# A change to a kernel

A Trainium2 kernel in Tile. Each change is traced through the code before it is run; then its result is given, and at the end why.

## The inputs

From the reference program:

~~~python
D_MODEL = 2048
BATCH = 1
SEQ = 512
DEPTH = 1
D_MIX = D_MODEL
D_FF = 4 * D_MODEL
CONV_W = 4
CHUNK = 64
EPS = 1e-6
ROPE_BASE = 10000.0
RWKV_LN_EPS = 64e-5
GDN_HEADS = 4
GDN_DK = D_MIX // 16
GDN_DV = D_MIX // 16
GDN_QK = GDN_HEADS * GDN_DK
GDN_V = GDN_HEADS * GDN_DV
GDN_PW = 2 * GDN_QK + 2 * GDN_V + 2 * GDN_HEADS
RET_HEADS = 4
RET_DV = D_MIX // 16
RET_DK = RET_DV // 2
RET_QK = RET_HEADS * RET_DK
RET_V = RET_HEADS * RET_DV
RET_PW = 2 * RET_QK + 2 * RET_V
M2_HEADS = 8
M2_HEADDIM = D_MIX // 32
M2_GROUPS = 2
M2_STATE = 128
M2_W = M2_HEADS * M2_HEADDIM
M2_BC = M2_GROUPS * M2_STATE
M2_PW = 2 * M2_W + 2 * M2_BC + M2_HEADS
RW_HEADS = 8
RW_N = D_MIX // 32
RW_W = RW_HEADS * RW_N
RW_W_LORA = 32
RW_A_LORA = 32
RW_G_LORA = 96
RW_PW = 3 * RW_W + RW_W_LORA + RW_A_LORA + RW_G_LORA
P_TOTAL = GDN_PW + RET_PW + M2_PW + RW_PW
kernel_name = 'hybrid_parallel_heads_block'
_first_inputs = setup_inputs
_narrow_inputs = setup_inputs
~~~

The reference program's inputs, by name, type and shape:

~~~text
x: float32 [1, 512, 2048]
norm1_w: float32 [1, 2048]
w_in: float32 [1, 2048, 6832]
gdn_conv_w: float32 [1, 4, 1536]
gdn_a_log: float32 [1, 4]
gdn_dt_bias: float32 [1, 4]
gdn_norm_w: float32 [1, 128]
ret_norm_w: float32 [1, 512]
m2_conv_w: float32 [1, 4, 1024]
m2_conv_b: float32 [1, 1024]
m2_a_log: float32 [1, 8]
m2_dt_bias: float32 [1, 8]
m2_d: float32 [1, 8]
m2_norm_w: float32 [1, 512]
rw_mu: float32 [1, 1696]
rw_w0: float32 [1, 512]
rw_w_up: float32 [1, 32, 512]
rw_a0: float32 [1, 512]
rw_a_up: float32 [1, 32, 512]
rw_g_up: float32 [1, 96, 512]
rw_k_k: float32 [1, 512]
rw_k_a: float32 [1, 512]
rw_r_k: float32 [1, 8, 64]
rw_ln_w: float32 [1, 512]
rw_ln_b: float32 [1, 512]
w_out: float32 [1, 2048, 2048]
norm2_w: float32 [1, 2048]
w_ffn_up: float32 [1, 2048, 8192]
w_ffn_down: float32 [1, 8192, 2048]
final_norm_w: float32 [2048]
~~~

## The kernel

This version passes the check below. Parts that the changes do not touch are left out, as marked.

~~~python
import math
from contextlib import ExitStack
import numpy as np
import concourse.bass as bass
import concourse.tile as tile
from concourse import mybir
from concourse._compat import with_exitstack
F32 = mybir.dt.float32
F32R = mybir.dt.float32r
AF = mybir.ActivationFunctionType
ALU = mybir.AluOpType
AX = mybir.AxisListType
PSUM = bass.MemoryType.PSUM
T = 512
D = 2048
DFF = 8192
EPS = 1e-6
RW_EPS = 64e-5
DECAY_C = 0.5 * math.exp(-0.5)
GDN0, RET0, M20, RW0 = 0, 2056, 3592, 5136
ORDER = [("D", 0), ("A", 0), ("D", 1), ("A", 1), ("D", 2), ("A", 2), ("D", 3), ("A", 3),
         ("C", 0), ("C", 1), ("B", 0), ("B", 1)]
QUANTUM = 4
# ... lines 24 to 40 left out
BLOCKS = _blocks()
PART = "--" + "".join(k * {"D": 3, "A": 4, "C": 6, "B": 6}[k] for k, _ in ORDER)
NBLK = len(BLOCKS)
_P = {}
_np = 0
for _n, _w in [("mu0", 1), ("mu1", 1), ("mu", 12), ("gconv", 48), ("mconv", 32), ("mconvb", 8),
               ("w0", 4), ("a0", 4), ("kk", 4), ("ka", 4), ("rk", 4), ("lnw", 4), ("lnb", 4),
               ("gnw", 1), ("rnw", 4), ("mnw", 4), ("alog", 12), ("dtb", 12), ("md", 8)]:
    _P[_n] = (_np, _w)
    _np += _w
NPAR = _np
_C = {}
# ... lines 53 to 59 left out
NCON = _nc
_L = ["reset", "dmask", "cos", "sin"]
# ... lines 62 to 64 left out
    def put(n, a):
        if n in _L:
            wide[_L.index(n)] = a
            return
        o, w = _C[n]
        c[:, o:o + w] = np.broadcast_to(a, (128, w)) if np.ndim(a) < 2 else a
# ... lines 71 to 84 left out
    def level(r, n, b):
        cc = np.arange(n)[None, :]
        return (r // (2 * b) == cc // (2 * b)) & (r % (2 * b) >= b) & (cc % (2 * b) < b)
# ... lines 88 to 107 left out
def _params(x):
    c = np.zeros((128, NPAR), np.float32)
    def put(n, a, k=0):
        o, _ = _P[n]
        a = np.asarray(a)
        if a.ndim == 1:
            a = a[:, None]
        c[:a.shape[0], o + k:o + k + a.shape[1]] = a
    mu = x["rw_mu"][0]
    put("mu0", np.concatenate([mu[1600:1696], mu[1568:1600]]))
    put("mu1", mu[1536:1568])
    put("mu", mu[:1536].reshape(12, 128).T)
    put("gconv", x["gdn_conv_w"][0].reshape(4, 12, 128).transpose(2, 1, 0).reshape(128, 48))
    put("mconv", x["m2_conv_w"][0].reshape(4, 8, 128).transpose(2, 1, 0).reshape(128, 32))
    put("mconvb", x["m2_conv_b"][0].reshape(8, 128).T)
    for n, k in [("w0", "rw_w0"), ("a0", "rw_a0"), ("kk", "rw_k_k"), ("ka", "rw_k_a"), ("rk", "rw_r_k"),
                 ("lnw", "rw_ln_w"), ("lnb", "rw_ln_b"), ("rnw", "ret_norm_w"), ("mnw", "m2_norm_w")]:
        put(n, x[k][0].reshape(4, 128).T)
    put("gnw", x["gdn_norm_w"][0])
    put("alog", np.broadcast_to(np.concatenate([x["gdn_a_log"][0], x["m2_a_log"][0]]), (128, 12)))
    put("dtb", np.broadcast_to(np.concatenate([x["gdn_dt_bias"][0], x["m2_dt_bias"][0]]), (128, 12)))
    put("md", np.broadcast_to(x["m2_d"][0], (128, 8)))
    return c
def _arrays(x):
# ... lines 132 to 148 left out
    return {
# ... lines 150 to 155 left out
        "lora": lora,
        "params": _params(x),
        "consts": _consts()[0],
        "wide": _consts()[1],
# ... lines 160 to 163 left out
def tile_trunk(ctx: ExitStack, tc: tile.TileContext, ins, out, dbg=None, parts="DACBOF"):
    nc = tc.nc
    V, A, PE, G = nc.vector, nc.scalar, nc.tensor, nc.gpsimd
    pool = lambda name, bufs, **kw: ctx.enter_context(tc.tile_pool(name=name, bufs=bufs, **kw))
    cp = pool("c", 1)
    pa = pool("a", 8)
    pw = pool("w", 3)
    pd = pool("d", 1, space=bass.MemoryType.DRAM)
    mix = ExitStack()
    ps = mix.enter_context(tc.tile_pool(name="s", bufs=1))
    pp = pool("pp", 2, space=PSUM)
    pm = pool("pm", 6, space=PSUM)
    NS, NM = 26, 6
    S = lambda n="s", dt=F32: ps.tile([128, 512], dt, tag="s", name=n, bufs=NS)
    M = lambda n="m": ps.tile([128, 1024], F32, tag="m", name=n, bufs=NM)
    BK = lambda n="bk": pm.tile([128, 512], F32, tag="bk", name=n)
    small = lambda n, w: ps.tile([128, w], F32, tag=f"q{w}", name=n, bufs=6)
    E128 = lambda n: ps.tile([128, 128], F32, tag="e", name=n, bufs=8)
    E8 = lambda n: E128(n).rearrange("p (c j) -> p c j", c=8)
    def keep_o(m, o):
        o_tiles[m] = pd.tile([128, 512], F32, tag=f"o{m}", name=f"o{m}")
        nc.sync.dma_start(o_tiles[m], o)
        debug(f"o{m}", o)
    con = cp.tile([128, NCON], F32, name="con")
    par = cp.tile([128, NPAR], F32, name="par")
    wide = {}
    def C(n, a=0, w=None):
        if n in _L:
            if n not in wide:
                wide[n] = S(n)
                nc.scalar.dma_start(wide[n], ins["wide"][_L.index(n)])
            return wide[n][:, a:a + (w or 512)]
        return con[:, _C[n][0] + a:_C[n][0] + a + (w or _C[n][1])]
    Pm = lambda n, a=0, w=1: par[:, _P[n][0] + a:_P[n][0] + a + w]
    ident = C("ident")
    def bc(ap, shape):
        return ap.broadcast_to(shape)
    def debug(name, ap):
        if dbg is not None and name in dbg:
            nc.sync.dma_start(dbg[name], ap)
    seq = []
    use = [b for b in range(NBLK) if b < 2 or PART[b] in parts]
    seq += [(ins["win"][b, q], 8 * len(BLOCKS[b])) for b in use for q in range(2)]
    if "O" in parts:
        seq += [(ins["wout"][n, q], 1024) for n in range(4) for q in (6, 7, 0, 1)]
        seq += 2 * [(ins["wout"][n, q], 1024) for n in range(4) for q in (4, 5, 2, 3)]
    if "F" in parts:
        def up(g, fs=range(4)):
            return [(ins["wup"][4 * g + f, q], 1024) for f in fs for q in range(2)]
        def down(g):
            return [(ins["wdn"][2 * g + q, n], 1024) for n in range(4) for q in range(2)]
        seq += up(0, (0, 1)) + up(0)
        for g in range(16):
            if g < 15:
                seq += up(g + 1)
            seq += down(g)
    raws, halves = {}, {}
    st = {"l": 0, "s": 0, "n": 0}
    def halves_of(i, w):
        if 2 <= i < 4:
            return S("wh", F32R), S("wl", F32R)
        if i >= len(seq) - 8 and "F" in parts:
            both = AT("wd").rearrange("p a t -> p (a t)")
            return both[:, :1024], both[:, 1024:]
        return [pw.tile([128, 1024], F32R, tag=t, name=t, bufs=3) for t in ("hi", "lo")]
    def ahead(more=0, by=V):
        while True:
            if st["s"] < min(st["l"], st["n"] + 2 + more):
                r, w = raws.pop(st["s"])
                h, l = halves_of(st["s"], w)
                A.copy(h[:, :w], r[:, :w])
                by.tensor_tensor(l[:, :w], r[:, :w], h[:, :w].bitcast(F32), op=ALU.subtract)
                halves[st["s"]] = (h, l)
                st["s"] += 1
            elif st["l"] < min(len(seq), st["n"] + 3 + more):
                ap, w = seq[st["l"]]
                r = pw.tile([128, 1024], F32, tag="raw", name="raw", bufs=2)
                nc.sync.dma_start(r[:, :w], ap[:, :w])
                raws[st["l"]] = (r, w)
                st["l"] += 1
            else:
                return
    def weights(more=0):
        ahead(more)
        w = halves.pop(st["n"])
        st["n"] += 1
        return w
    def split(dst_h, dst_l, src):
        A.copy(dst_h, src)
        V.tensor_tensor(dst_l, src, dst_h.bitcast(F32), op=ALU.subtract)
    mhalf = cp.tile([128, 16], F32, name="mhalf")
    phalf = cp.tile([128, 16], F32, name="phalf")
    G.memset(mhalf, -0.5)
    G.memset(phalf, 0.5)
    warm = small("warm", 2)
    A.activation(warm, mhalf[:, 0:2], AF.Tanh)
    EN = mybir.EngineType
    order = tc.manual_schedule(engines={EN.PE, EN.SP})
    order.__enter__()
    xt = {}
    def load_x(t):
        xt[t] = [S(f"x{t}_{i}") for i in range(4)]
        for i in range(4):
            nc.sync.dma_start(xt[t][i], ins["x"][128 * t:128 * t + 128, 512 * i:512 * i + 512])
    rows = [S(f"row{i}")[0:1] for i in range(4)]
    for i in range(4):
        nc.scalar.dma_start(rows[i], ins["norms"][0:1, 512 * i:512 * i + 512])
    load_x(0)
    nc.scalar.dma_start(con[:, 0:128], ins["consts"][:, 0:128])
    one = cp.tile([1, 128], F32, name="one")
    G.memset(one, 1.0)
    load_x(1)
    def row_bc(i):
        bk = BK()
        PE.matmul(bk, one, rows[i], start=True, stop=True)
        r = S(f"nw{i}")
        V.tensor_copy(r, bk)
        return r
    def rsqrt(dst, src, n):
        G.tensor_tensor(dst, src, mhalf[:, :n], op=ALU.pow)
    def squares(ss, src, i):
        A.activation(S("junk"), src, AF.Square, accum_out=ss[:, i:i + 1])
    def mean_rsqrt(src, ss=None):
        s1 = small("s1", 2)
        if ss is None:
            ss = small("ss", 4)
            for i in range(4):
                squares(ss, src[i], i)
        V.tensor_reduce(s1[:, 0:1], ss, axis=AX.X, op=ALU.add)
        V.tensor_scalar(s1[:, 0:1], s1[:, 0:1], 1.0 / D, EPS, op0=ALU.mult, op1=ALU.add)
        rsqrt(s1[:, 1:2], s1[:, 0:1], 1)
        return s1[:, 1:2]
    def norm_i(src, rs, row, dst, i):
        V.scalar_tensor_tensor(dst[i], src[i], rs, row[i], op0=ALU.mult, op1=ALU.mult)
    def norm(src, rs, row, dst):
        for i in range(4):
            norm_i(src, rs, row, dst, i)
    def norm_T(xn, ah, al, t, parts=range(4)):
        for i in parts:
            bk = BK()
            for k in range(4):
                PE.transpose(bk[:, 128 * k:128 * k + 128], xn[i][:, 128 * k:128 * k + 128], ident)
            c = slice(128 * t, 128 * t + 128)
            split(ah[i][:, :, c], al[i][:, :, c], bk.rearrange("p (k t) -> p k t", k=4))
    AT = lambda n: pa.tile([128, 4, 512], F32R, tag="a", name=n)
    ahi = [AT(f"ah{i}") for i in range(4)]
    alo = [AT(f"al{i}") for i in range(4)]
    nrow = [row_bc(i) for i in range(4)]
    rs0 = mean_rsqrt(xt[0])
    ahead(by=G)
    load_x(2)
    rs1 = mean_rsqrt(xt[1])
    norm(xt[0], rs0, nrow, xt[0])
    norm_T(xt[0], ahi, alo, 0)
    norm(xt[1], rs1, nrow, xt[1])
    load_x(3)
    ahead(2)
    nc.sync.dma_start(par, ins["params"])
    nc.sync.dma_start(con[:, 128:], ins["consts"][:, 128:])
    lora = M("lora")
    nc.sync.dma_start(lora, ins["lora"])
    norm_T(xt[1], ahi, alo, 1)
    norm(xt[2], mean_rsqrt(xt[2]), nrow, xt[2])
    hb = cp.tile([128, 8], F32, name="hb")
    A.mul(hb[:, 0:4], Pm("w0", 0, 4), 0.5)
    A.mul(hb[:, 4:8], Pm("a0", 0, 4), 0.5)
    omu = cp.tile([128, 14], F32, name="omu")
    V.tensor_scalar(omu, Pm("mu0", 0, 14), -1.0, 1.0, op0=ALU.mult, op1=ALU.add)
    oka = cp.tile([128, 4], F32, name="oka")
    V.tensor_scalar(oka, Pm("ka", 0, 4), -1.0, 1.0, op0=ALU.mult, op1=ALU.add)
    hn = cp.tile([128, 9], F32, name="hn")
    A.mul(hn[:, 0:5], Pm("gnw", 0, 5), 0.5)
    hmd = cp.tile([128, 8], F32, name="hmd")
    A.mul(hmd, Pm("md", 0, 8), 0.5)
    blk = [0]
    def proj():
        w = len(BLOCKS[use[blk[0]]])
        blk[0] += 1
        acc = pp.tile([128, 512], F32, tag="pp", name="acc")
        n = 0
        for q in range(2):
            h, l = weights()
            for k in range(8):
                kk = 8 * q + k
                wh, wl = h[:, w * k:w * k + w], l[:, w * k:w * k + w]
                rh, rl = ahi[kk // 4][:, kk % 4], alo[kk // 4][:, kk % 4]
                for a, b in ((wh, rh), (wh, rl), (wl, rh)):
                    PE.matmul(acc[:w], a, b, start=n == 0, stop=n == 47)
                    n += 1
                    if n % QUANTUM == 0 and n < 48:
                        yield "Q"
        ahead()
        yield "Q"
        return acc
    def lora_proj():
        wts = [weights(more=2) for _ in range(4)]
        accs = [pp.tile([128, 512], F32, tag="pp", name="acc") for _ in range(2)]
        for th in range(2):
            ts = slice(256 * th, 256 * th + 256)
            for b in range(2):
                w, n = len(BLOCKS[b]), 0
                for kk in range(16):
                    h, l = wts[2 * b + kk // 8]
                    k = kk % 8
                    wh, wl = h[:, w * k:w * k + w], l[:, w * k:w * k + w]
                    rh, rl = ahi[kk // 4][:, kk % 4, ts], alo[kk // 4][:, kk % 4, ts]
                    for x, y in ((wh, rh), (wh, rl), (wl, rh)):
                        PE.matmul(accs[b][:w, ts], x, y, start=n == 0, stop=n == 47)
                        n += 1
                if th == 0:
                    if b == 0:
                        norm(xt[3], mean_rsqrt(xt[3]), nrow, xt[3])
                    norm_T(xt[2 + b], ahi, alo, 2 + b)
                yield "Q"
        ahead()
        blk[0] += 2
        return accs
    o_tiles = {}
    def shift(acc, mu, om, rows=slice(0, 128), dst=None):
        m = dst if dst is not None else S("mix")
        A.activation(m[rows], acc[rows], AF.Copy, scale=om[rows])
        V.scalar_tensor_tensor(m[rows, 1:512], acc[rows, 0:511], mu[rows], m[rows, 1:512], op0=ALU.mult, op1=ALU.add)
        return m
    keep = cp.tile([128, 4, 60], F32, name="keep")
    lx = {}
    def lora_blocks():
        b0, b1 = yield from lora_proj()
        m0 = S("m0")
        shift(b0, Pm("mu0"), omu[:, 0:1], dst=m0)
        A.activation(m0[:96], m0[:96], AF.Tanh, scale=0.5)
        V.tensor_scalar(m0[:96], m0[:96], 0.5, 0.5, op0=ALU.mult, op1=ALU.add)
        lx["m0"] = m0
        m1 = S("m1")
        shift(b1, Pm("mu1"), omu[:, 1:2], rows=slice(0, 32), dst=m1)
        A.activation(m1[:32], m1[:32], AF.Tanh)
        A.copy(m1[32:48], b1[32:48])
        lx["m1"] = m1
        yield "P"
        yield 6
        bk = BK()
        for c in range(4):
            PE.transpose(bk[:, 16 * c:16 * c + 16], m1[32:48, 128 * c:128 * c + 128], ident[32:48, 32:48])
        b3 = bk[:, 0:64].rearrange("p (c k) -> p c k", c=4)
        beta, dt, la = keep[:, :, 0:4], keep[:, :, 4:16], keep[:, :, 16:28]
        A.activation(beta, b3[:, :, 0:4], AF.Tanh, scale=0.5)
        V.tensor_scalar(beta, beta, 0.5, 0.5, op0=ALU.mult, op1=ALU.add)
        u = ps.tile([128, 6, 48], F32, tag="u6", name="u", bufs=1)
        v = lambda i: u[:, i].rearrange("p (c k) -> p c k", c=4)
        V.tensor_tensor(v(0), b3[:, :, 4:16], bc(Pm("dtb", 0, 12).unsqueeze(1), (128, 4, 12)), op=ALU.add)
        A.activation(u[:, 1], u[:, 0], AF.Abs)
        A.activation(u[:, 1], u[:, 1], AF.Exp, scale=-1.0)
        V.tensor_scalar(u[:, 2], u[:, 1], 2.0, None, op0=ALU.add)
        V.reciprocal(u[:, 2], u[:, 2])
        V.tensor_tensor(u[:, 2], u[:, 2], u[:, 1], op=ALU.mult)
        V.tensor_tensor(u[:, 3], u[:, 2], u[:, 2], op=ALU.mult)
        V.tensor_scalar(u[:, 4], u[:, 3], 2.0 / 19, None, op0=ALU.mult)
        for k in range(8, 0, -1):
            V.scalar_tensor_tensor(u[:, 4], u[:, 4], 2.0 / (2 * k + 1), u[:, 3], op0=ALU.add, op1=ALU.mult)
        V.scalar_tensor_tensor(u[:, 4], u[:, 4], 2.0, u[:, 2], op0=ALU.add, op1=ALU.mult)
        V.tensor_scalar(u[:, 5], u[:, 0], 0.0, None, op0=ALU.max)
        V.tensor_tensor(dt, v(4), v(5), op=ALU.add)
        ea = small("ea", 12)
        A.activation(ea, Pm("alog", 0, 12), AF.Exp)
        V.scalar_tensor_tensor(la, dt, -1.0, bc(ea.unsqueeze(1), (128, 4, 12)), op0=ALU.mult, op1=ALU.mult)
        lx["beta"], lx["dt"], lx["la"] = beta, dt, la
        yield 12
        lc = small("lc", 48)
        V.tensor_copy(lc.rearrange("p (c k) -> p c k", c=4), la)
        bk = BK()
        for i, m in enumerate(("uincl", "mgt", "ones")):
            PE.matmul(bk[:, 48 * i:48 * i + 48], C(m), lc, start=True, stop=True)
        ex = cp.tile([128, 3, 4, 12], F32, name="ex")
        A.activation(ex.rearrange("p a c k -> p (a c k)"), bk[:, 0:144], AF.Exp)
        lx["eg"], lx["etail"], lx["etot"] = ex[:, 0], ex[:, 1], ex[:, 2]
    def inverse_base(LT16, cnt):
        XT16 = E8("XT16")[:, :cnt]
        V.tensor_copy(XT16, bc(C("i16").unsqueeze(1), (128, cnt, 16)))
        for i in range(15, 0, -1):
            xi, tm = E8("xi")[:, :cnt], E8("xm")[:, :cnt]
            w = slice(i, 16)
            V.stream_shuffle(xi[:, :, w], XT16[:, :, w], [(p // 16) * 16 + i for p in range(32)])
            V.tensor_tensor(tm[:, :, w], xi[:, :, w], bc(LT16[:, :, i:i + 1], (128, cnt, 16 - i)), op=ALU.mult)
            V.tensor_tensor(XT16[:, :, w], XT16[:, :, w], tm[:, :, w], op=ALU.subtract)
            yield 1
        return XT16
    def rwkv(j):
        v3 = lambda q: q.rearrange("p (c t) -> p c t", c=8)
        half = (slice(0, 64), slice(64, 128))
        cols = slice(128 * j, 128 * j + 128)
        m0, m1 = lx["m0"], lx["m1"]
        r = shift((yield from proj()), Pm("mu", j), omu[:, 2 + j:3 + j])
        bk = BK()
        PE.matmul(bk, lora[0:32, 512 + 128 * j:640 + 128 * j], m1[0:32], start=True, stop=True)
        sw = S("sw")
        A.activation(sw, bk, AF.Tanh, scale=0.5, bias=hb[:, j:j + 1])
        V.tensor_scalar(sw, sw, 1.0, None, op0=ALU.add)
        cs = S("cs")
        V.tensor_tensor_scan(cs, C("reset"), sw, 0.0, ALU.mult, ALU.add)
        gn = v3(S("gn"))
        A.activation(gn, v3(cs), AF.Exp, scale=-DECAY_C)
        gi = S("gi")
        A.activation(gi, cs, AF.Exp, scale=DECAY_C)
        gc = small("gc", 8)
        V.tensor_copy(gc, gn[:, :, 63])
        k = shift((yield from proj()), Pm("mu", 4 + j), omu[:, 6 + j:7 + j])
        bk = BK()
        PE.matmul(bk, lora[96:128, cols], m0[96:128], start=True, stop=True)
        a = S("a")
        A.activation(a, bk, AF.Tanh, scale=0.5, bias=hb[:, 4 + j:5 + j])
        V.tensor_scalar(a, a, 0.5, 0.5, op0=ALU.mult, op1=ALU.add)
        kr = S("kr")
        V.tensor_scalar(kr, k, Pm("kk", j), None, op0=ALU.mult)
        sq = S("sq")
        A.activation(sq, kr, AF.Square)
        kp = S("kp")
        V.tensor_scalar(kp, a, Pm("ka", j), oka[:, j:j + 1], op0=ALU.mult, op1=ALU.add)
        V.tensor_tensor(kp, kp, k, op=ALU.mult)
        v = shift((yield from proj()), Pm("mu", 8 + j), omu[:, 10 + j:11 + j])
        yield "P"
        bk = BK()
# ... lines 484 to 488 left out
        V.tensor_reduce(n2, v3(nd), axis=AX.X, op=ALU.add)
        V.tensor_scalar(n2, n2, EPS, None, op0=ALU.add)
        V.reciprocal(n2, n2)
        V.tensor_scalar(nn2, n2, -1.0, None, op0=ALU.mult)
        rk = S("rk")
        V.scalar_tensor_tensor(rk, r, Pm("rk", j), kp, op0=ALU.mult, op1=ALU.mult)
        AR = M("AR").rearrange("p (c x t) -> p c x t", c=8, x=2)
        KB = M("KB").rearrange("p (c x t) -> p c x t", c=8, x=2)
# ... lines 497 to 499 left out
        V.tensor_tensor(kr, kr, a, op=ALU.mult)
# ... lines 501 to 505 left out
        VX = [v3(S("VX0")), v3(S("VX1"))]
# ... lines 507 to 517 left out
        V.tensor_tensor(bv, bk, v, op=ALU.mult)
        yield 4
        KT = []
        for h in range(2):
# ... lines 522 to 525 left out
            A.copy(kt, v3(bk))
            KT.append(kt)
            yield 1
        Ph = []
        for h in range(2):
            p = M("Ph").rearrange("p (c x t) -> p c x t", c=8, x=2)
            for q in range(2):
# ... lines 533 to 539 left out
                yield 1
            Ph.append(p)
        rb = (half[1], half[0])
        cm = S("cm")
# ... lines 544 to 552 left out
        XT = v3(S("XT"))
# ... lines 554 to 556 left out
        def quad(fn_l, fn_r):
            bk = v3(BK())
            for c in range(8):
                for h in range(2):
                    PE.matmul(bk[rb[h], c], fn_l(h, c), fn_r(h, c), start=True, stop=True)
            return bk
        X = v3(S("X"))
        A.copy(X, quad(lambda h, c: XT[rb[h], c], lambda h, c: C("i2")[rb[h]]))
        yield 2
        for lv in range(2):
            bk = quad(lambda h, c: Ph[h][rb[h], c, 0], lambda h, c: X[rb[h], c])
            U = v3(S("U"))
# ... lines 569 to 577 left out
        Y = v3(S("Y"))
        Sx = None
        for c in range(8):
            Z = E128("Z")[:, 0:64]
# ... lines 582 to 616 left out
        V.tensor_reduce(mu8, Y, axis=AX.X, op=ALU.add)
        V.tensor_scalar(mu8, mu8, 1.0 / 64, None, op0=ALU.mult)
        V.tensor_tensor(Y, Y, bc(mu8.unsqueeze(2), (128, 8, 64)), op=ALU.subtract)
# ... lines 620 to 622 left out
        V.tensor_reduce(va, sq, axis=AX.X, op=ALU.add)
        V.tensor_scalar(va, va, 1.0 / 64, RW_EPS, op0=ALU.mult, op1=ALU.add)
        rs = small("rs", 8)
        rsqrt(rs, va, 8)
        V.tensor_tensor(Y, Y, bc(rs.unsqueeze(2), (128, 8, 64)), op=ALU.mult)
        bg = BK()
        PE.matmul(bg, lora[0:96, cols], m0[0:96], start=True, stop=True)
# ... lines 630 to 637 left out
        o = S("oD")
        V.scalar_tensor_tensor(o, bk, Pm("lnw", j), bv, op0=ALU.mult, op1=ALU.add)
        V.scalar_tensor_tensor(o, o, Pm("lnb", j), g, op0=ALU.add, op1=ALU.mult)
        keep_o(12 + j, o)
    def conv(acc, wname, blkno, bias=None):
        o = S("cv")
        w = lambda i: Pm(wname, 4 * blkno + i)
        if bias is None:
            A.activation(o, acc, AF.Copy, scale=w(3))
        else:
            A.activation(o, acc, AF.Identity, scale=w(3), bias=bias)
        for s in (1, 2, 3):
            V.scalar_tensor_tensor(o[:, s:512], acc[:, 0:512 - s], w(3 - s), o[:, s:512], op0=ALU.mult, op1=ALU.add)
        return o
    def silu2(dst, x):
        th = S("th")
        A.activation(th, x, AF.Tanh, scale=0.5)
        V.scalar_tensor_tensor(dst, th.rearrange("p (c t) -> p c t", c=4), 1.0, x.rearrange("p (c t) -> p c t", c=4),
                               op0=ALU.add, op1=ALU.mult)
    def q4(ap):
        return ap.rearrange("p (c t) -> p c t", c=4)
    def decays(k):
        lam = q4(S("lam"))
        V.tensor_tensor(lam, bc(C("mgt").unsqueeze(1), (128, 4, 128)), bc(lx["la"][:, :, k:k + 1], (128, 4, 128)), op=ALU.mult)
        return lam
    def decayT(lam):
        bk = BK()
        for c in range(4):
            PE.matmul(bk[:, 128 * c:128 * c + 128], lam[:, c], C("uincl"), start=True, stop=True)
        e = S("e")
        A.activation(e, bk, AF.Exp)
        return q4(e)
    def gdn(h):
        KQ = M("KQ").rearrange("p (c x t) -> p c x t", c=4, x=2)
# ... lines 672 to 684 left out
        def four_T(src):
            bk = q4(BK())
            for c in range(4):
                PE.transpose(bk[:, c], src(c), ident)
            return bk
        def sums(bk, ss):
            jk = q4(S("jk"))
            A.activation(jk, bk, AF.Square)
            V.tensor_reduce(ss, jk, axis=AX.X, op=ALU.add)
# ... lines 694 to 701 left out
        V.tensor_scalar(rk, rk, 0.5, None, op0=ALU.mult)
        V.tensor_tensor(gs, gs, bc(E.unsqueeze(2), (128, 4, 128)), op=ALU.mult)
# ... lines 704 to 708 left out
        LT, QT = q4(S("LT")), q4(S("QT"))
# ... lines 710 to 727 left out
        XT = q4(S("XT"))
# ... lines 729 to 731 left out
        def four(fn_l, fn_r):
            bk = q4(BK())
            for c in range(4):
                PE.matmul(bk[:, c], fn_l(c), fn_r(c), start=True, stop=True)
            return bk
        X = q4(S("X"))
        A.copy(X, four_T(lambda c: XT[:, c]))
        yield 2
        for lv in range(3):
            bk = four(lambda c: LT[:, c], lambda c: X[:, c])
            U = q4(S("U"))
# ... lines 743 to 751 left out
        O = q4(S("O"))
        Sx = None
        for c in range(4):
            if Sx is None:
                R = vs[:, c]
            else:
                zb = BK("zb")
                PE.matmul(zb[:, :128], KQ[:, c, 0], Sx, start=True, stop=True)
                R = E128("R")
# ... lines 761 to 789 left out
        A.activation(sq, O, AF.Square)
        va, rs = small("va", 4), small("rs", 4)
        V.tensor_reduce(va, sq, axis=AX.X, op=ALU.add)
        V.scalar_tensor_tensor(va, va, 1.0 / 128, eq, op0=ALU.mult, op1=ALU.add)
        rsqrt(rs, va, 4)
        V.tensor_tensor(O, O, bc(rs.unsqueeze(2), (128, 4, 128)), op=ALU.mult)
        yield 6
        bk = four_T(lambda c: O[:, c])
        o = S("oA")
        V.scalar_tensor_tensor(q4(o), bk, hn[:, 0:1], q4(zg), op0=ALU.mult, op1=ALU.mult)
        keep_o(h, o)
    def tposes(dst, src, engine=None):
        bk = q4(BK())
        for c in range(4):
            PE.transpose(bk[:, c], src[:, 128 * c:128 * c + 128], ident)
        if dst is not None:
            A.copy(dst, bk)
        return bk
    def ssd(g):
        h4 = lambda ap: ap.rearrange("p c (h v) -> p c h v", h=4)
        B2, C2 = S("B2"), S("C2")
        lam = decays(4 + 4 * g)
        silu2(q4(B2), conv((yield from proj()), "mconv", 4 + g, Pm("mconvb", 4 + g)))
        Mh = [decayT(lam)]
        lam = decays(5 + 4 * g)
        silu2(q4(C2), conv((yield from proj()), "mconv", 6 + g, Pm("mconvb", 6 + g)))
        Bt = q4(S("Bt"))
        tposes(Bt, B2)
        Mh.append(decayT(lam))
        lam = decays(6 + 4 * g)
        x2 = M("x2").rearrange("p (c y) -> p c y", c=4)
        xc = S("xc")
        silu2(q4(xc), conv((yield from proj()), "mconv", 2 * g, Pm("mconvb", 2 * g)))
        bk = q4(BK())
        for c in range(4):
# ... lines 825 to 827 left out
        V.tensor_tensor(cb, bk, bc(C("uincl").unsqueeze(1), (128, 4, 128)), op=ALU.mult)
        Mh.append(decayT(lam))
        lam = decays(7 + 4 * g)
        xc1 = S("xc1")
        silu2(q4(xc1), conv((yield from proj()), "mconv", 2 * g + 1, Pm("mconvb", 2 * g + 1)))
        tposes(x2[:, :, 0:128], xc)
        Mh.append(decayT(lam))
        for hh in range(4):
            V.tensor_tensor(Mh[hh], Mh[hh], cb, op=ALU.mult)
# ... lines 837 to 840 left out
        dt8 = ps.tile([128, 4, 4], F32, tag="dt8", name="dt8", bufs=2)
        V.tensor_scalar(dt8, lx["dt"][:, :, 4 + 4 * g:8 + 4 * g], 0.125, None, op0=ALU.mult)
        xd = M("xd").rearrange("p (c y) -> p c y", c=4)
        V.tensor_tensor(h4(xd), h4(x2), bc(dt8.unsqueeze(3), (128, 4, 4, 64)), op=ALU.mult)
# ... lines 845 to 858 left out
        V.tensor_tensor(h4(xd), h4(xd), bc(lx["etail"][:, :, 4 + 4 * g:8 + 4 * g].unsqueeze(3), (128, 4, 4, 64)), op=ALU.mult)
        V.tensor_tensor(h4(x2), h4(x2), bc(hmd[:, 4 * g:4 * g + 4].unsqueeze(1).unsqueeze(3), (128, 4, 4, 64)), op=ALU.mult)
        V.tensor_tensor(y, y, x2, op=ALU.add)
        yield 3
        H = None
        for c in range(4):
            if H is not None:
                qb = BK("qb")
                PE.matmul(qb[:, 0:256], C2[:, 128 * c:128 * c + 128], H, start=True, stop=True)
                oi = ps.tile([128, 256], F32, tag="oi2", name="oi2", bufs=2)
# ... lines 869 to 871 left out
            if c < 3:
                sb = BK("sb")
                PE.matmul(sb[:, 0:256], Bt[:, c], xd[:, c], start=True, stop=True)
                Hn = ps.tile([128, 256], F32, tag="H", name="H", bufs=2)
# ... lines 876 to 881 left out
                H = Hn
                yield 2
        V.tensor_tensor(y, y, zs, op=ALU.mult)
        va, rs = small("va", 4), small("rs", 4)
        for c in range(4):
            sq = S("sq")
            A.activation(sq[:, 0:256], y[:, c], AF.Square, accum_out=va[:, c:c + 1])
        V.tensor_scalar(va, va, 1.0 / 256, 4 * EPS, op0=ALU.mult, op1=ALU.add)
        rsqrt(rs, va, 4)
        V.tensor_tensor(y, y, bc(rs.unsqueeze(2), (128, 4, 256)), op=ALU.mult)
        yield 7
        for b in range(2):
# ... lines 894 to 896 left out
            o = S("oC")
            A.activation(q4(o), bk, AF.Copy, scale=Pm("mnw", 2 * g + b))
            keep_o(8 + 2 * g + b, o)
            yield 1
    def ret(j):
        swap = [i ^ 1 for i in range(32)]
        def rot(acc):
            q = S("rq")
            A.copy(q, acc)
            r = S("rr")
            V.tensor_tensor(r, q, C("cos"), op=ALU.mult)
            V.stream_shuffle(q, q, swap)
            V.tensor_tensor(q, q, C("sin"), op=ALU.mult)
            V.tensor_tensor(r, r, q, op=ALU.add)
            return r
# ... lines 912 to 914 left out
        V.tensor_tensor(qd, qr, bc(C("qdec", 128 * j, 128).unsqueeze(1), (128, 4, 128)), op=ALU.mult)
        kf = rot((yield from proj()))
        kr = q4(kf)
        v0, v1 = S("rv0"), S("rv1")
        A.copy(v0, (yield from proj()))
        kd = S("kd").rearrange("p (c h d) -> p c h d", c=4, h=2)
        bk = tposes(None, kf)
        V.tensor_tensor(kd, bk.rearrange("p c (h d) -> p c h d", h=2),
                        bc(C("kdec", 2 * j, 2).unsqueeze(1).unsqueeze(3), (128, 4, 2, 64)), op=ALU.mult)
        vt = [q4(S("vt0")), q4(S("vt1"))]
        PT = [q4(S("PT0")), q4(S("PT1"))]
        def scores(hh):
            bk = q4(BK())
            for c in range(4):
                PE.matmul(bk[:, c], kr[half[hh], c], qr[half[hh], c], start=True, stop=True)
            V.tensor_tensor(PT[hh], bk, bc(C("dmask", 128 * (2 * j + hh), 128).unsqueeze(1), (128, 4, 128)), op=ALU.mult)
        A.copy(v1, (yield from proj()))
        tposes(vt[0], v0)
        scores(0)
        zg = [S("zg0"), S("zg1")]
        silu2(q4(zg[0]), (yield from proj()))
        tposes(vt[1], v1)
        scores(1)
        sb = q4(BK("sb"))
        R = q4(S("R"))
        for hh in range(2):
            for c in range(3):
                PE.matmul(sb[half[hh], c], kd[:, c, hh], vt[hh][:, c], start=True, stop=True)
        V.tensor_copy(R[:, 0], sb[:, 0])
        for c in (1, 2):
            V.scalar_tensor_tensor(R[:, c], R[:, c - 1], C("rdec", j, 1), sb[:, c], op0=ALU.mult, op1=ALU.add)
        silu2(q4(zg[1]), (yield from proj()))
        yield "P"
        ocs = []
        for hh in range(2):
            ob = q4(BK("ob"))
            for c in range(4):
                PE.matmul(ob[:, c], PT[hh][:, c], vt[hh][:, c], start=True, stop=c == 0)
                if c > 0:
                    PE.matmul(ob[:, c], qd[half[hh], c], R[half[hh], c - 1], start=False, stop=True)
            mu4, va, rs = small("mu4", 4), small("va", 4), small("rs", 4)
            V.tensor_reduce(mu4, ob, axis=AX.X, op=ALU.add)
            V.tensor_scalar(mu4, mu4, 1.0 / 128, None, op0=ALU.mult)
            oc = q4(S("oc"))
            V.tensor_tensor(oc, ob, bc(mu4.unsqueeze(2), (128, 4, 128)), op=ALU.subtract)
            sq = q4(S("sq"))
            A.activation(sq, oc, AF.Square)
            V.tensor_reduce(va, sq, axis=AX.X, op=ALU.add)
            V.tensor_scalar(va, va, 1.0 / 128, EPS, op0=ALU.mult, op1=ALU.add)
            rsqrt(rs, va, 4)
            V.tensor_tensor(oc, oc, bc(rs.unsqueeze(2), (128, 4, 128)), op=ALU.mult)
            ocs.append(oc)
            yield 3
        yield 6
        for hh in range(2):
            bk = q4(BK())
            for c in range(4):
                PE.transpose(bk[:, c], ocs[hh][:, c], ident)
            o = S("oB")
            V.scalar_tensor_tensor(q4(o), bk, hn[:, 1 + 2 * j + hh:2 + 2 * j + hh], q4(zg[hh]), op0=ALU.mult, op1=ALU.mult)
            keep_o(4 + 2 * j + hh, o)
    units = {"D": rwkv, "A": gdn, "C": ssd, "B": ret}
    active = []
    def tick():
        for a in list(active):
            a[1] -= 1
            while a[1] <= 0:
                w = next(a[0], None)
                if w is None:
                    active.remove(a)
                    break
                a[1] = w
    def run(gen):
        for v in gen:
            if v == "P":
                active.append([gen, 1])
                return
            tick()
    def og_load(g):
        ol = []
        for i in range(4):
            ol.append(S("ol"))
            nc.scalar.dma_start(ol[i], o_tiles[4 * g + i])
        return ol
    run(lora_blocks())
    order.__exit__(None, None, None)
    order = tc.manual_schedule(engines={EN.PE})
    order.__enter__()
    ols = {}
    for kind, j in ORDER:
        if (kind, j) == ORDER[-1] and "O" in parts:
            ols = {g: og_load(g) for g in (3, 0)}
        if kind in parts:
            run(units[kind](j))
    if "O" not in parts:
        while active:
            tick()
        order.__exit__(None, None, None)
        mix.close()
        return
    groups = {}
    def og(g, ol):
        hi, lo = AT(f"oh{g}"), AT(f"ol{g}")
        groups[g] = [(hi[:, i], lo[:, i]) for i in range(4)]
        for i in range(4):
            split(*groups[g][i], ol[i])
    def wout(accs, order, ts=range(4)):
        last = len(order) * 2 - 1
        for qi in range(len(order) * 2):
            h, l = weights()
            grp = groups[order[qi // 2]]
            for acc, t in zip(accs, ts):
                tt = slice(128 * t, 128 * t + 128)
                for k in range(2):
                    gh, gl = grp[2 * (qi % 2) + k]
                    ws = slice(512 * k, 512 * k + 512)
                    PE.matmul(acc, gh[:, tt], h[:, ws], start=qi == 0 and k == 0, stop=False)
                    PE.matmul(acc, gh[:, tt], l[:, ws], start=False, stop=False)
                    PE.matmul(acc, gl[:, tt], h[:, ws], start=False, stop=qi == last and k == 1)
                yield "Q"
    def wout_add(accs, n, ts=range(4)):
        for acc, t in zip(accs, ts):
            V.tensor_tensor(ht[t][n], ht[t][n], acc, op=ALU.add)
    for g in (3, 0):
        og(g, ols[g])
    accs = [BK("wo") for _ in range(4)]
    for _ in wout(accs, (3, 0)):
        tick()
    while active:
        tick()
    order.__exit__(None, None, None)
    mix.close()
    pf = ctx.enter_context(tc.tile_pool(name="f", bufs=1, reuse_waits="tile"))
    S = lambda n="s", dt=F32: pf.tile([128, 512], dt, tag="s", name=n, bufs=32)
    small = lambda n, w: pf.tile([128, w], F32, tag=f"q{w}", name=n, bufs=6)
    ht = [[S(f"h{t}_{n}") for n in range(4)] for t in range(4)]
    HT = lambda n: pf.tile([128, 512], F32R, tag="h1", name=n, bufs=16)
    def load_h(n, t):
        nc.sync.dma_start(ht[t][n], ins["x"][128 * t:128 * t + 128, 512 * n:512 * n + 512])
    nrow2 = [S(f"n2w{i}") for i in range(4)]
    todo = []
    def step():
        if todo:
            next(todo[0], None) is None and todo.pop(0)
    def bring():
        for t in range(4):
            load_h(1, t)
            yield 1
        for g in (2, 1):
            groups[g] = [(HT("obh"), HT("obl")) for _ in range(4)]
            ol = []
            for i in range(4):
                ol.append(S("ol"))
                nc.sync.dma_start(ol[i], o_tiles[4 * g + i])
                if i:
                    split(*groups[g][i - 1], ol[i - 1])
                yield 1
            split(*groups[g][3], ol[3])
        for n in (2, 3):
            for t in range(4):
                load_h(n, t)
                yield 1
        for i in range(4):
            nc.sync.dma_start(nrow2[i], ins["norms"][1:2, 512 * i:512 * i + 512].broadcast_to([128, 512]))
            yield 1
    for t in range(4):
        load_h(0, t)
    wout_add(accs, 0)
    todo.append(bring())
    for n in range(1, 4):
        accs = [pp.tile([128, 512], F32, tag="pp", name="acc") if n == 1 and t < 2 else BK("wo") for t in range(4)]
        for _ in wout(accs, (3, 0)):
            step()
        wout_add(accs, n)
    def norm2(t, ss):
        rs = mean_rsqrt(None, ss)
        xn = [S("xn") for _ in range(4)]
        yield 1
        for i in range(4):
            norm_i(ht[t], rs, nrow2, xn, i)
            yield 1
        for i in range(4):
            norm_T(xn, mhi, mlo, t, (i,))
            yield 1
    def pass2(th):
        ts = (2 * th, 2 * th + 1)
        ss = [small("ss", 4) for _ in ts]
        for n in range(4):
            accs = [BK("wo") for _ in ts]
            for _ in wout(accs, (2, 1), ts):
                step()
            wout_add(accs, n, ts)
            for t in ts:
                squares(ss[t % 2], ht[t][n], n)
        for t in ts:
            todo.append(norm2(t, ss[t % 2]))
    def up_half(th):
        ts = slice(256 * th, 256 * th + 256)
        for f in range(2):
            n = 0
            for q in range(2):
                h, l = weights()
                for k in range(8):
                    kk = 8 * q + k
                    wh, wl = h[:, 128 * k:128 * k + 128], l[:, 128 * k:128 * k + 128]
                    rh, rl = mhi[kk // 4][:, kk % 4, ts], mlo[kk // 4][:, kk % 4, ts]
                    for a, b in ((wh, rh), (wh, rl), (wl, rh)):
                        PE.matmul(accs[f][:, ts], a, b, start=n == 0, stop=n == 47)
                        n += 1
                    if k % 3 == 0:
                        step()
    def relu2(acc):
        r, s = S("r"), S("r2")
        A.activation(r, acc, AF.Relu)
        V.tensor_tensor(s, r, r, op=ALU.mult)
        hi, lo = HT("h1h"), HT("h1l")
        split(hi, lo, s)
        return hi, lo
    def mlp_up(fs=range(4)):
        res = []
        for f in fs:
            acc = pp.tile([128, 512], F32, tag="pp", name="acc")
            n = 0
            for q in range(2):
                h, l = weights()
                for k in range(8):
                    kk = 8 * q + k
                    wh, wl = h[:, 128 * k:128 * k + 128], l[:, 128 * k:128 * k + 128]
                    rh, rl = mhi[kk // 4][:, kk % 4], mlo[kk // 4][:, kk % 4]
                    for a, b in ((wh, rh), (wh, rl), (wl, rh)):
                        PE.matmul(acc, a, b, start=n == 0, stop=n == 47)
                        n += 1
            res.append(relu2(acc))
        return res
    def down_tile(hs, w, t, n):
        ts = slice(128 * t, 128 * t + 128)
        acc = BK("dn")
        for k in range(4):
            h, l = w[k // 2]
            ws = slice(512 * (k % 2), 512 * (k % 2) + 512)
            hh, hl = hs[k]
            PE.matmul(acc, hh[:, ts], h[:, ws], start=k == 0, stop=False)
            PE.matmul(acc, hh[:, ts], l[:, ws], start=False, stop=False)
            PE.matmul(acc, hl[:, ts], h[:, ws], start=False, stop=k == 3)
        V.tensor_tensor(ht[t][n], ht[t][n], acc, op=ALU.add)
    def mlp_down(hs, last=False):
        for n in range(4):
            w = [weights(2 * n if last else 0), weights(2 * n if last else 0)]
            for t in range(4):
                down_tile(hs, w, t, n)
    order = tc.manual_schedule(engines={mybir.EngineType.PE})
    order.__enter__()
    pass2(0)
    mhi = [AT(f"mh{i}") for i in range(4)]
    mlo = [AT(f"ml{i}") for i in range(4)]
    pass2(1)
    for t in range(4):
        for n in range(4):
            debug(f"h{t}_{n}", ht[t][n])
    if "F" not in parts:
        order.__exit__(None, None, None)
        return
    accs = [pp.tile([128, 512], F32, tag="pp", name="acc") for _ in range(2)]
    up_half(0)
    while todo:
        step()
    up_half(1)
    order.__exit__(None, None, None)
    cur = [relu2(acc) for acc in accs] + mlp_up((2, 3))
    for g in range(15):
        nxt = mlp_up()
        mlp_down(cur, last=g == 14)
        cur = nxt
    frow = [S(f"fw{i}") for i in range(4)]
    for i in range(4):
        nc.scalar.dma_start(frow[i], ins["norms"][2:3, 512 * i:512 * i + 512].broadcast_to([128, 512]))
    wl = [weights() for _ in range(8)]
    for t in range(4):
        ss, s1 = small("ss", 4), small("s1", 2)
        for n in range(4):
            down_tile(cur, wl[2 * n:2 * n + 2], t, n)
            A.activation(S("junk"), ht[t][n], AF.Square, accum_out=ss[:, n:n + 1])
        V.tensor_reduce(s1[:, 0:1], ss, axis=AX.X, op=ALU.add)
        V.tensor_scalar(s1[:, 0:1], s1[:, 0:1], 1.0 / D, EPS, op0=ALU.mult, op1=ALU.add)
        rsqrt(s1[:, 1:2], s1[:, 0:1], 1)
        for i in range(4):
            V.scalar_tensor_tensor(ht[t][i], ht[t][i], s1[:, 1:2], frow[i], op0=ALU.mult, op1=ALU.mult)
            (nc.sync, nc.scalar)[i % 2].dma_start(out[0, 128 * t:128 * t + 128, 512 * i:512 * i + 512], ht[t][i])
def kernel(**inputs):
    import concourse.bacc as _bacc
    from concourse.bass_utils import run_bass_kernel_spmd as _run
    nc = _bacc.Bacc("TRN2", target_bir_lowering=False, num_devices=1)
    arrays, ins = {}, {}
    for name, a in _arrays(inputs).items():
        arrays[f"in_{name}_dram"] = a
        ins[name] = nc.dram_tensor(f"in_{name}_dram", a.shape, mybir.dt.from_np(a.dtype), kind="ExternalInput").ap()
    out = nc.dram_tensor("out_0_dram", (1, T, D), F32, kind="ExternalOutput").ap()
    with tile.TileContext(nc) as tc:
        tile_trunk(tc, ins, out)
    r = _run(nc, [arrays], core_ids=[0])
    return r.results[0]["out_0_dram"]
~~~

## The check

Each version is built for the chip and then run in the instruction-level simulator with its race detector on. The run must end, and the outputs must be finite and agree with the reference within bounds. A version can fail by a data race, a semaphore race, a deadlock, NaN or inf, wrong values, a read of memory that it has not written, or a refusal by the build. The simulator fills memory that was never written with NaN and refuses most reads of bytes that still belong to an earlier tile. Tile gives a tile its slot at its first write; tiles of one tag take their slots in the order in which the code first writes them, while other ready work may be reordered; a deadlock over slots is found when the kernel is built.

## Change 1, to the kernel above

~~~diff
--- before.py
+++ after.py
@@ -258,8 +258,14 @@
     warm = small("warm", 2)
     A.activation(warm, mhalf[:, 0:2], AF.Tanh)
     EN = mybir.EngineType
-    order = tc.manual_schedule(engines={EN.PE, EN.SP})
-    order.__enter__()
+    order = []
+    def in_order(*engines):
+        if order:
+            order.pop().__exit__(None, None, None)
+        if engines:
+            order.append(tc.manual_schedule(engines=set(engines)))
+            order[0].__enter__()
+    in_order(EN.PE, EN.SP, EN.Activation, EN.DVE)
     xt = {}
     def load_x(t):
         xt[t] = [S(f"x{t}_{i}") for i in range(4)]
@@ -309,32 +315,31 @@
     ahi = [AT(f"ah{i}") for i in range(4)]
     alo = [AT(f"al{i}") for i in range(4)]
     nrow = [row_bc(i) for i in range(4)]
-    rs0 = mean_rsqrt(xt[0])
+    rs = [mean_rsqrt(xt[0]), mean_rsqrt(xt[1])]
+    norm(xt[0], rs[0], nrow, xt[0])
+    load_x(2)
+    load_x(3)
+    for i in range(4):
+        norm_T(xt[0], ahi, alo, 0, (i,))
+        norm_i(xt[1], rs[1], nrow, xt[1], i)
     ahead(by=G)
-    load_x(2)
-    rs1 = mean_rsqrt(xt[1])
-    norm(xt[0], rs0, nrow, xt[0])
-    norm_T(xt[0], ahi, alo, 0)
-    norm(xt[1], rs1, nrow, xt[1])
-    load_x(3)
+    for i in range(4):
+        norm_T(xt[1], ahi, alo, 1, (i,))
+    nc.sync.dma_start(par, ins["params"])
     ahead(2)
-    nc.sync.dma_start(par, ins["params"])
     nc.sync.dma_start(con[:, 128:], ins["consts"][:, 128:])
     lora = M("lora")
     nc.sync.dma_start(lora, ins["lora"])
-    norm_T(xt[1], ahi, alo, 1)
     norm(xt[2], mean_rsqrt(xt[2]), nrow, xt[2])
-    hb = cp.tile([128, 8], F32, name="hb")
-    A.mul(hb[:, 0:4], Pm("w0", 0, 4), 0.5)
-    A.mul(hb[:, 4:8], Pm("a0", 0, 4), 0.5)
-    omu = cp.tile([128, 14], F32, name="omu")
-    V.tensor_scalar(omu, Pm("mu0", 0, 14), -1.0, 1.0, op0=ALU.mult, op1=ALU.add)
-    oka = cp.tile([128, 4], F32, name="oka")
-    V.tensor_scalar(oka, Pm("ka", 0, 4), -1.0, 1.0, op0=ALU.mult, op1=ALU.add)
-    hn = cp.tile([128, 9], F32, name="hn")
-    A.mul(hn[:, 0:5], Pm("gnw", 0, 5), 0.5)
-    hmd = cp.tile([128, 8], F32, name="hmd")
-    A.mul(hmd, Pm("md", 0, 8), 0.5)
+    hb, omu, oka, hn, hmd = (cp.tile([128, w], F32, name=n) for n, w in
+                             (("hb", 8), ("omu", 14), ("oka", 4), ("hn", 9), ("hmd", 8)))
+    def derived():
+        A.mul(hb[:, 0:4], Pm("w0", 0, 4), 0.5)
+        A.mul(hb[:, 4:8], Pm("a0", 0, 4), 0.5)
+        V.tensor_scalar(omu, Pm("mu0", 0, 14), -1.0, 1.0, op0=ALU.mult, op1=ALU.add)
+        V.tensor_scalar(oka, Pm("ka", 0, 4), -1.0, 1.0, op0=ALU.mult, op1=ALU.add)
+        A.mul(hn[:, 0:5], Pm("gnw", 0, 5), 0.5)
+        A.mul(hmd, Pm("md", 0, 8), 0.5)
     blk = [0]
     def proj():
         w = len(BLOCKS[use[blk[0]]])
@@ -375,6 +380,8 @@
                         norm(xt[3], mean_rsqrt(xt[3]), nrow, xt[3])
                     norm_T(xt[2 + b], ahi, alo, 2 + b)
                 yield "Q"
+        in_order(EN.PE)
+        derived()
         ahead()
         blk[0] += 2
         return accs
@@ -997,9 +1004,6 @@
             nc.scalar.dma_start(ol[i], o_tiles[4 * g + i])
         return ol
     run(lora_blocks())
-    order.__exit__(None, None, None)
-    order = tc.manual_schedule(engines={EN.PE})
-    order.__enter__()
     ols = {}
     for kind, j in ORDER:
         if (kind, j) == ORDER[-1] and "O" in parts:
@@ -1009,7 +1013,7 @@
     if "O" not in parts:
         while active:
             tick()
-        order.__exit__(None, None, None)
+        in_order()
         mix.close()
         return
     groups = {}
@@ -1042,7 +1046,7 @@
         tick()
     while active:
         tick()
-    order.__exit__(None, None, None)
+    in_order()
     mix.close()
     pf = ctx.enter_context(tc.tile_pool(name="f", bufs=1, reuse_waits="tile"))
     S = lambda n="s", dt=F32: pf.tile([128, 512], dt, tag="s", name=n, bufs=32)
@@ -1162,8 +1166,7 @@
             w = [weights(2 * n if last else 0), weights(2 * n if last else 0)]
             for t in range(4):
                 down_tile(hs, w, t, n)
-    order = tc.manual_schedule(engines={mybir.EngineType.PE})
-    order.__enter__()
+    in_order(EN.PE)
     pass2(0)
     mhi = [AT(f"mh{i}") for i in range(4)]
     mlo = [AT(f"ml{i}") for i in range(4)]
@@ -1172,14 +1175,14 @@
         for n in range(4):
             debug(f"h{t}_{n}", ht[t][n])
     if "F" not in parts:
-        order.__exit__(None, None, None)
+        in_order()
         return
     accs = [pp.tile([128, 512], F32, tag="pp", name="acc") for _ in range(2)]
     up_half(0)
     while todo:
         step()
     up_half(1)
-    order.__exit__(None, None, None)
+    in_order()
     cur = [relu2(acc) for acc in accs] + mlp_up((2, 3))
     for g in range(15):
         nxt = mlp_up()
~~~

### Trace

1. The hunks, in order.
 - Hunk 1: `order` becomes a list with a helper `in_order`. The first region pins PE, SP, Activation and DVE to code order; before, it pinned PE and SP.
 - Hunk 2: the start is reordered: both `mean_rsqrt` calls first, `load_x(2)` and `load_x(3)` earlier, `norm_T` and `norm_i` interleaved, `ahead(by=G)` later, and `par` loaded before `ahead(2)`. Tags touched include "s" (26 slots), "raw" (2), "hi"/"lo" (3), "bk" (6 banks), and the small tags. `hb, omu, oka, hn, hmd` are created in a generator and filled in `derived()`.
 - Hunk 3: `in_order(EN.PE)` and `derived()` follow the loops of `lora_proj`.
 - Remaining hunks: the exit and entry after `run(lora_blocks())` are removed, and the other exits and entries become `in_order()` or `in_order(EN.PE)`.

2. The region helper. `in_order` pops and exits any open region, then opens a new one. The sequence is four engines, then PE inside `lora_proj`, then none before `mix.close()`, then PE for `pass2`, then none after `up_half(1)`. Each exit finds its own object. The four-engine region therefore covers everything traced from `load_x(0)` to the end of both `th` loops of `lora_proj`. The nesting closes.

3. Derived constants. Does any reader of `omu` or `hb` come before `derived()`? `omu[:, 0:1]` is read in `lora_blocks` after `lora_proj` returns, and `hb` in `rwkv` later still. `derived()` runs before that return, and `par` was loaded by `nc.sync.dma_start(par, ins["params"])` earlier. The operands are the old ones. The five tiles are made with distinct `name=` values but no `tag`. The default tag is the variable name, and how that is found inside a generator is not on the page, so this point stays open and the verdict does not rest on it.

4. Tag "s" at the start. Four row tiles, `x0`, `x1` and four `nw` make 16, and two `mean_rsqrt` calls add 8 `junk`, giving 24 first writes. `load_x(2)` and `load_x(3)` add 8, for 32. The rows were last read in `row_bc`, and each `junk` has only its Square, so 12 slots come free from instructions earlier in the code. Live then: `nw` 4 plus `x0` to `x3` 16, or 20. `wh`/`wl` for indices 2 and 3 add 4, after `norm_T(xt[0], ...)` and `norm_T(xt[1], ...)` have read out 8. No wait on a later reader arises here.

5. In-place norms. `norm(xt[0], rs[0], nrow, xt[0])` precedes the transposes of `xt[0]`. Each `norm_i(xt[1], ...)` precedes `norm_T(xt[1], ...)`. The values are as before, and Tile tracks the dependencies.

6. The weight pipeline up to `lora_proj`, by hand. Counters l = loaded, s = split, n = used.
 - `ahead(by=G)`, n=0: load 0, split 0 into hi/lo allocation 1, load 1, split 1 into allocation 2, load 2. Split 2 is refused because s=2 is not below min(3, 2). State l=3, s=2.
 - `ahead(2)`, n=0: split limit 4, load limit 5. Split 2 and split 3 go to `S("wh")`, `S("wl")` by `if 2 <= i < 4`; loads 3 and 4 are issued. State l=5, s=4.
 With two "raw" slots, raw 2 follows split 0 and raw 4 follows split 2. Those splits come earlier in the code than the loads, so SP's order closes.

7. The four calls in `wts = [weights(more=2) for _ in range(4)]`.
 - Call 1, n=0: limits 4 and 5, nothing to do. Pops pair 0, n=1.
 - Call 2, n=1: split limit min(5, 5), so split 4 takes hi/lo allocation 3; load 5. Pops pair 1, n=2.
 - Call 3, n=2: split limit min(6, 6), so split 5 takes hi/lo allocation 4; load 6. Pops pair 2, n=3.
 - Call 4, n=3: split 6 takes hi/lo allocation 5; load 7. Pops pair 3, n=4.
 The tags have `bufs=3`. The live pairs are 0, 1 and 4, so `A.copy(h[:, :w], r[:, :w])` of split 5 needs the slot of pair 0 or 1, or later 4. Pair 4 is first used by `proj` after `lora_proj`.

8. When does pair 0 become free? The loops read `h, l = wts[2 * b + kk // 8]` for both values of `th`. Pair 0 is read at b=0, kk 0 to 7, in th=0 and again in th=1. Pair 1 is read at b=0, kk 8 to 15, likewise. The last reader of either is in th=1.

9. What does th=1 need? Its moving operands are `ahi[kk // 4][:, kk % 4, ts]` with ts = 256 to 511. Columns 256 to 383 are written by `norm_T(xt[2 + b], ahi, alo, 2 + b)` at b=0 and columns 384 to 511 at b=1, both within th=0. `norm_T` calls `split`, whose high half is `A.copy(dst_h, src)` on ScalarE. The Square activations of `mean_rsqrt(xt[3])` are on ScalarE too. All of these stand after the four `weights` calls in code order.

10. Does the new region join these into a cycle? ScalarE is now pinned to code order, so its stream reads: copy of split 5, copy of split 6, Squares of `xt[3]`, copies of `norm_T` for t=2, then t=3. The copy of split 5 waits for pair 0's slot. That slot waits for the th=1 matmuls. Those matmuls wait for the `norm_T` copies, which stand behind the copy of split 5 on ScalarE. The cycle closes. DVE carries a second form: the subtract of split 5 stands before the low-half subtracts of `norm_T`.

11. Could another path free a slot? `in_order(EN.PE)` releases ScalarE and DVE only after both loops have been traced, so it does not cover this stretch. The `yield "Q"` inside the loops reaches `tick()` with `active` empty, so nothing is traced there. `halves_of` gives "s" tiles only to indices 2 and 3 and to the last eight. Before the change ScalarE and DVE were free here, so the scheduler could place the `norm_T` work ahead of splits 5 and 6; pinned PE and SP alone made no cycle, since SP's blocked load of raw 7 has no load needed by th=1 behind it.

12. The remaining hunks. The later `in_order` calls pin PE as before and touch no tile. The Trainium skill's page on ScalarE's queue side calls ScalarE and VectorE strict FIFO, which agrees with a blocked head holding up all behind it.

13. Weighing. The open point on default tags is only possible. The slot cycle of steps 7 to 10 follows from printed counts, and holds on every schedule that respects the pinned order. It involves slots, so it should be found when the kernel is built. The forecast is a deadlock: the fourth "hi" tile waits for a reader that needs later ScalarE work.

Verdict before the run: it deadlocks (chance of passing: 5 in 100).

### Result

The version deadlocked.

~~~text
DeadlockException: Deadlock detected!
Tile raw_311 (needed by I-312, InstDMACopy from kernel.py::241) is waiting for a slot of tag 'raw' (without tag= or offset=, a tile's tag is its name) of pool 'w' (bufs=2); all of that tag's slots are held by raw_299, raw_305.
Tile hi_301 (needed by I-303, InstTensorCopy from kernel.py::234) is waiting for a slot of tag 'hi' (without tag= or offset=, a tile's tag is its name) of pool 'w' (bufs=3); all of that tag's slots are held by hi_216, hi_222, hi_295.
If the tiles on a line above must be live at the same time, raise bufs= for their tag or give some of them another tag.
  line 1215, in kernel: with tile.TileContext(nc) as tc:
~~~

## Trying a fix

Steps 7 to 10 found it. `hi_301` is the high tile of split 5; `hi_216`, `hi_222` and `hi_295` are pairs 0, 1 and 4. `raw_311` is load 7, behind `raw_299` and `raw_305`, loads 5 and 6. Splits 5 and 6 must follow the loops.

~~~diff
--- before.py
+++ after.py
@@ -362,5 +362,5 @@
         return acc
     def lora_proj():
-        wts = [weights(more=2) for _ in range(4)]
+        wts = [weights() for _ in range(4)]
         accs = [pp.tile([128, 512], F32, tag="pp", name="acc") for _ in range(2)]
         for th in range(2):
~~~

With `more` at 0, the four calls add only split 4 and load 5: pairs 0, 1 and 4 fill the three slots. Split 5 then comes from the `ahead()` after `in_order(EN.PE)`, where ScalarE and DVE are free. Pairs 2 and 3 are already split by `ahead(2)`. In the pinned start the "s" tag needs about 20 of 26 slots at once. The remaining risk is a fault hidden in the pinned start or in left-out lines; it looks small. Chance of passing: 88 in 100.

The patched version passed the check.

The run confirms that `weights()` in `lora_proj` lets the pinned region close; the patched version was not run on a chip. The patch cures the cycle and keeps all four engines pinned, but gives up issuing splits 5 and 6 and loads 6 and 7 before the loops. The cause's "must follow the loops" is too strong: with three slots, split 5 could also stand after the last `norm_T` of `th` = 0, which no run tested.

## Why change 1 failed

A split that reuses a slot waits for the slot's last reader. On an engine held to code order, nothing that this reader needs may stand behind the split. The rule comes from the code's counts and the message.

The call `weights(more=2)` stood in the passing kernel too. There only PE and SP were pinned, so the `norm_T` work on ScalarE and DVE could go before the blocked splits.

On a chip. The build stops while the instructions are being ordered, so no program exists and nothing reaches a chip.

The trace in hindsight. One sentence of step 11 is false: `halves_of` gives "s" tiles only to indices 2 and 3, and the last eight get `AT("wd")`, which has tag "a" of pool `pa`. The verdict does not rest on it, since splits 4, 5 and 6 use "hi" and "lo" either way. Step 12 names the wrong page: it is the Trainium skill's pages on TensorE and on PSUM that call the ScalarE and VectorE queues strict FIFO. Steps 7 to 10 decided it, and their counts hold.

Step 3's doubt about the five tiles made in a generator is settled by the message, which says that without `tag=` or `offset=` "a tile's tag is its name"; the names differ. The message does not name the `norm_T` instructions, so that half of the cycle rests on the code. The patched version agrees with it: its four `weights()` calls split only pair 4, it keeps the four-engine region, and it passes.

To carry over. When a change pins more engines to code order, run the prefetch counters through the region and check, for each load or split that reuses a slot, that the readers it waits for need nothing, directly or through another engine, that stands behind it on a pinned engine.
